# A change to a kernel

A Trainium2 kernel in Tile. Each change is traced through the code before it is run; then its result is given, and at the end why.

## The inputs

From the reference program:

~~~python
D_MODEL = 1024
BATCH = 1
SEQ = 256
DEPTH = 2
MIX_WIDTH = D_MODEL
CONV_WIDTH = MIX_WIDTH // 2
CONV_GROUPS = 4
CONV_WIN = 31
DN_WIDTH = MIX_WIDTH - CONV_WIDTH
DN_HEADS = 4
DN_HEAD_DIM = DN_WIDTH // DN_HEADS
SHORT_CONV = 4
CHUNK = 64
D_FF_DENSE = 2816
N_EXPERTS = 8
TOP_K = 2
D_FF_EXPERT = 3584
N_DENSE = (DEPTH + 1) // 2
N_MOE = DEPTH // 2
DEEPNORM_ALPHA = (2 * DEPTH) ** 0.25
DEEPNORM_BETA = (8 * DEPTH) ** -0.25
LN_EPS = 1e-5
RMS_EPS = 1e-6
L2_EPS = 1e-6
IN_SIZES = (CONV_WIDTH, CONV_WIDTH, DN_WIDTH, DN_WIDTH, DN_WIDTH, DN_WIDTH, DN_HEADS, DN_HEADS)
IN_COLS = sum(IN_SIZES)
IN_SPLITS = tuple(int(s) for s in np.cumsum(IN_SIZES)[:-1])
kernel_name = "hybrid_conformer_deltanet_deepnorm_moe"
_drawn_inputs = setup_inputs
def setup_inputs(seed: int = 0) -> dict:
    key = jax.random.key(seed)
    ks = jax.random.split(key, 24)
    f32 = jnp.float32
    nrm = lambda k, shape, scale: jax.random.normal(k, shape, f32) * scale
    dt = jnp.exp(jax.random.uniform(ks[8], (DEPTH, DN_HEADS), f32, np.log(1e-3), np.log(1e-1)))
    return {
        "x": nrm(ks[0], (BATCH, SEQ, D_MODEL), 1.0),
        "w_in": nrm(ks[1], (DEPTH, D_MODEL, IN_COLS), D_MODEL ** -0.5),
        "conv_dw_w": nrm(ks[2], (DEPTH, CONV_WIN, CONV_WIDTH), CONV_WIN ** -0.5),
        "conv_dw_b": nrm(ks[3], (DEPTH, CONV_WIDTH), 0.02),
        "conv_ln_g": 1.0 + nrm(ks[4], (DEPTH, CONV_WIDTH), 0.02),
        "conv_ln_b": nrm(ks[5], (DEPTH, CONV_WIDTH), 0.02),
        "short_conv_w": nrm(ks[6], (DEPTH, SHORT_CONV, 3 * DN_WIDTH), SHORT_CONV ** -0.5),
        "a_log": jnp.log(jax.random.uniform(ks[7], (DEPTH, DN_HEADS), f32, 1.0, 16.0)),
        "dt_bias": dt + jnp.log(-jnp.expm1(-dt)),
        "out_norm_g": 1.0 + nrm(ks[9], (DEPTH, DN_HEAD_DIM), 0.02),
        "w_out": nrm(ks[10], (DEPTH, MIX_WIDTH, D_MODEL), MIX_WIDTH ** -0.5 * DEEPNORM_BETA),
        "ln_mix_g": 1.0 + nrm(ks[11], (DEPTH, D_MODEL), 0.02),
        "ln_mix_b": nrm(ks[12], (DEPTH, D_MODEL), 0.02),
        "ffn_w_gate": nrm(ks[13], (N_DENSE, D_MODEL, D_FF_DENSE), D_MODEL ** -0.5),
        "ffn_w_up": nrm(ks[14], (N_DENSE, D_MODEL, D_FF_DENSE), D_MODEL ** -0.5),
        "ffn_w_down": nrm(ks[15], (N_DENSE, D_FF_DENSE, D_MODEL), D_FF_DENSE ** -0.5 * DEEPNORM_BETA),
        "router_w": nrm(ks[16], (N_MOE, D_MODEL, N_EXPERTS), D_MODEL ** -0.5),
        "moe_w_gate": nrm(ks[17], (N_MOE, N_EXPERTS, D_MODEL, D_FF_EXPERT), D_MODEL ** -0.5),
        "moe_w_up": nrm(ks[18], (N_MOE, N_EXPERTS, D_MODEL, D_FF_EXPERT), D_MODEL ** -0.5),
        "moe_w_down": nrm(ks[19], (N_MOE, N_EXPERTS, D_FF_EXPERT, D_MODEL), D_FF_EXPERT ** -0.5 * DEEPNORM_BETA),
        "ln_ffn_g": 1.0 + nrm(ks[20], (DEPTH, D_MODEL), 0.02),
        "ln_ffn_b": nrm(ks[21], (DEPTH, D_MODEL), 0.02),
    }
def setup_inputs(seed=0):
    import zlib
    import numpy as np
    out = dict(_drawn_inputs(seed))
    spreads = {}
    factors = {'conv_dw_b': 4.045, 'conv_ln_g': 5.105, 'conv_ln_b': 5.693, 'out_norm_g': 8.0}
    for name, (base, spread) in spreads.items():
        noise = np.random.default_rng([zlib.crc32(name.encode()), seed]).standard_normal(out[name].shape)
        drawn = base * np.exp(spread * noise) if base else spread * noise
        out[name] = __import__('jax').numpy.asarray(drawn.astype(out[name].dtype))
    for name, factor in factors.items():
        out[name] = (out[name] * factor).astype(out[name].dtype)
    return out
~~~

## The kernel

This version passes the check below. Parts that the changes do not touch are left out, as marked.

~~~python
from contextlib import ExitStack
import concourse.bass as bass
import concourse.tile as tile
from concourse import mybir
from concourse._compat import with_exitstack
F32 = mybir.dt.float32
F32R = mybir.dt.float32r
BF16 = mybir.dt.bfloat16
I32 = mybir.dt.int32
U32 = mybir.dt.uint32
AF = mybir.ActivationFunctionType
OP = mybir.AluOpType
PSUM = bass.MemoryType.PSUM
P = 128
T = 256
D = 1024
KD = 8
NH = 4
CT = 4
CW = 31
NE = 8
FF = 2816
FE = 3584
ALPHA = 4.0 ** 0.25
LEVELS = (16, 32, 64)
NPOOL = 12
# ... lines 27 to 33 stand in the diff
C_M16, C_EYE4, C_N = C_B16 + 128, C_B16 + 256, C_B16 + 384
S_DWW, S_DWB, S_LNG, S_LNB, S_SCW, S_ALOG, S_DTB = 0, 124, 128, 132, 136, 184, 188
S_N = 192
@with_exitstack
def tile_hybrid_trunk(ctx: ExitStack, tc: tile.TileContext, A: dict, out: bass.AP, stop=None):
    nc = tc.nc
    pe, act, dve, pool = nc.tensor, nc.scalar, nc.vector, nc.gpsimd
    const = ctx.enter_context(tc.tile_pool(name="const", bufs=1))
    stream = ctx.enter_context(tc.tile_pool(name="stream", bufs=2))
    acts = ctx.enter_context(tc.tile_pool(name="acts", bufs=1))
    tiny = ctx.enter_context(tc.tile_pool(name="tiny", bufs=2))
    xT = stream.tile([P, KD, T], F32, name="xT", tag="raw", bufs=RAW_BUFS)
    nc.sync.dma_start(xT, A["xt"])
    cst = stream.tile([P, C_N], F32, name="cst", tag="raw", bufs=RAW_BUFS)
    nc.scalar.dma_start(cst, A["cst"])
    small = const.tile([P, 2, S_N], F32, name="small")
    nc.scalar.dma_start(small, A["small"])
    wlog = stream.tile([P, 3, KD, 32], F32, name="wlog", tag="raw", bufs=RAW_BUFS)
    nc.scalar.dma_start(wlog, A["wlog"])
    xs = acts.tile([P, 2, D], F32, name="xs")
    nc.scalar.dma_start(xs, A["x"])
    ong = const.tile([P, 2, P], F32, name="ong")
    nc.scalar.dma_start(ong, bass.AP(tensor=A["on_g"].tensor, offset=A["on_g"].offset, ap=[[0, P], [P, 2], [1, P]]))
    keep = const.tile([P, 4, P], F32, name="keep")
    dve.tensor_copy(keep, cst[:, 0:4 * P].rearrange("p (a c) -> p a c", a=4))
    ident, triu, striu, iota = [keep[:, i] for i in range(4)]
    maskb = const.tile([P, len(LEVELS) + 3, P], BF16, name="maskb")
    dve.tensor_copy(maskb, cst[:, C_MASK:].rearrange("p (a c) -> p a c", c=P))
    mask = [maskb[:, i] for i in range(len(LEVELS))]
    b16, m16, eye4 = [maskb[:, len(LEVELS) + i] for i in range(3)]
    ident_a = const.tile([P, P], F32, name="ident_a")
    dve.tensor_scalar(ident_a, ident, ALPHA, None, op0=OP.mult)
    ones = const.tile([P, P], F32, name="ones")
    dve.memset(ones, 1.0)
    onesm = const.tile([P, P], F32, name="onesm")
    dve.memset(onesm, 1.0 / 512.0)
    eps6 = const.tile([P, 1], F32, name="eps6")
    dve.memset(eps6, 1e-6)
    identb = const.tile([P, P], BF16, name="identb")
    dve.tensor_copy(identb, ident)
    negm = const.tile([P, 2, NH, P], BF16, name="negm")
    for i, c in enumerate((C_NEGA, C_NEGL)):
# ... lines 76 to 81 stand in the diff
        h = const.tile(shape, F32R, name=name + "h")
        l = const.tile(shape, F32R, name=name + "l")
# ... lines 84 to 97 stand in the diff
        hi = stream.tile([P, 1024], F32R, name="whi", bufs=HL_BUFS)
        low = stream.tile([P, 1024], F32R, name="wlo", bufs=HL_BUFS)
        src = raw[:, i * 1024:(i + 1) * 1024]
        act.activation(hi, src, AF.Copy)
        eng.tensor_tensor(low, src, hi.bitcast(F32), op=OP.subtract)
        return hi, low
    def halves(ap, eng):
        raw = load_w(ap)
        for i in range(2):
            yield i, *split_half(raw, i, eng)
    def rsqrt(v, n, tag):
        y = tiny.tile([P, n], F32, name="rs_y" + tag)
        t = tiny.tile([P, n], F32, name="rs_t" + tag)
        dve.tensor_scalar(t.bitcast(I32), v.bitcast(I32), 1, None, op0=OP.logical_shift_right)
        dve.tensor_scalar(y.bitcast(I32), t.bitcast(I32), -1.0, float(0x5F3759DF), op0=OP.mult, op1=OP.add)
        for _ in range(3):
            dve.tensor_tensor(t, y, y, op=OP.mult)
            dve.scalar_tensor_tensor(t, t, -0.5, v, op0=OP.mult, op1=OP.mult)
            dve.scalar_tensor_tensor(y, t, 1.5, y, op0=OP.add, op1=OP.mult)
        return y
    def prod3(ps, ah, al, bh, bl, start, stop):
        pe.matmul(ps, ah, bh, start=start, stop=False, skip_group_check=True)
# ... lines 120 to 133 stand in the diff
        mv = tiny.tile([P, 2], F32, name="ln_mv")
        dve.bn_aggr(mv, st)
        v = tiny.tile([P, 1], F32, name="ln_v")
        dve.tensor_scalar(v, mv[:, 1:2], 1e-5, None, op0=OP.add)
        rstd = rsqrt(v, 1, "1")
        for hf in range(2):
            hs = slice(hf * 512, (hf + 1) * 512)
            dve.scalar_tensor_tensor(xs[:, tb, hs], rs[hf], mv[:, 0:1], gb[:, 0, hs], op0=OP.subtract, op1=OP.mult)
            dve.scalar_tensor_tensor(xs[:, tb, hs], xs[:, tb, hs], rstd, gb[:, 1, hs], op0=OP.mult, op1=OP.add)
            if last is not None:
                nc.sync.dma_start(last[:, hs], xs[:, tb, hs])
                continue
            pt = psum.tile([P, 4, P], F32, name="tr")
# ... lines 147 to 152 stand in the diff
        pl = psum.tile([32, T], F32, name="sm")
        for k in range(KD):
            prod3(pl, wh[:, k], wl[:, k], xTh[:, k], xTl[:, k], k == 0, k == KD - 1)
        ls = pl_.tile([32, T], F32, name=name + "_ls")
        dve.tensor_copy(ls, pl)
        pt = psum.tile([P, 2, 32], F32, name="sm")
        for tb in range(2):
            pe.transpose(pt[:, tb], ls[:, tb * P:(tb + 1) * P], ident[:32, :32])
        lg = pl_.tile([P, 2, 32], F32, name=name + "_lg")
        dve.tensor_copy(lg, pt)
        return lg
    def mixer(l):
        with tc.tile_pool(name="mix", bufs=1) as mx, tc.tile_pool(name="mixps", bufs=1, space=PSUM) as psum_:
            class PS:
                @staticmethod
                def tile(shape, dt, name):
# ... lines 169 to 175 stand in the diff
                return m[:, None, :].to_broadcast([P, n, P])
            def inproj(g):
                pp = psum.tile([P, 2, T], F32, name="mm")
                for hf, hi, lo in halves(A["win"][l, g], dve if g in LO_DVE else pool):
                    for m in range(2):
                        for kk in range(4):
                            k, c = 4 * hf + kk, slice(kk * 256 + m * P, kk * 256 + (m + 1) * P)
                            prod3(pp[:, m], hi[:, c], lo[:, c], xTh[:, k], xTl[:, k], k == 0 and m == 0, k == KD - 1)
                return pp
            hp = mx.tile([P, CT, T + CW - 1], F32, name="hp")
            dve.memset(hp[:, :, 0:CW - 1], 0.0)
            def glu(half, g):
                pg = inproj(g)
                sg = mx.tile([P, 2, T], F32, name="sg", tag="scacc", bufs=2)
                act.activation(sg, pg, AF.Tanh, scale=0.5)
                pv = inproj(g + 1)
                dve.scalar_tensor_tensor(hp[:, 2 * half:2 * half + 2, CW - 1:], sg, 1.0, pv, op0=OP.add, op1=OP.mult)
            def shortconv(g, base, dst):
                for half in range(2):
                    acc = mx.tile([P, 2, T], F32, name="scacc", bufs=2)
                    pp = inproj(g + half)
                    for m in range(2):
                        c = 2 * half + m
                        w = sm_[:, S_SCW + 4 * (base + c):S_SCW + 4 * (base + c) + 4]
                        act.activation(acc[:, m], pp[:, m], AF.Copy, scale=w[:, 3:4])
                        for s in (1, 2, 3):
                            dve.scalar_tensor_tensor(acc[:, m, s:], pp[:, m, :T - s], w[:, 3 - s:4 - s], acc[:, m, s:],
                                                     op0=OP.mult, op1=OP.add)
                    act.activation(dst[:, 2 * half:2 * half + 2], acc, AF.Silu)
            def logit_chain():
                lg = rowlogits(mx, psum, wlh[:, l], wll[:, l], "lg")
# ... lines 207 to 210 left out
                act.activation(eb, lg[:, :, 0:NH], AF.Exp, scale=-1.0)
                dve.tensor_tensor(ab, lg[:, :, NH:2 * NH], sm_[:, None, S_DTB:S_DTB + NH].to_broadcast([P, 2, NH]), op=OP.add)
                dve.scalar_tensor_tensor(ax, ab, -1.0, ab, op0=OP.mult, op1=OP.max)
                act.activation(ea, ax, AF.Exp, scale=-1.0)
                uu = mx.tile([P, 2, 2, NH], F32, name="uu")
                dve.tensor_scalar(uu[:, 0], eb, 1.0, None, op0=OP.add)
                dve.tensor_scalar(uu[:, 1], ea, 1.0, None, op0=OP.add)
# ... lines 218 to 220 left out
                dve.reciprocal(ru, uu)
                cr = mx.tile([P, 2, NH], F32, name="cr")
                dve.scalar_tensor_tensor(cr, uu[:, 1], -1.0, ea, op0=OP.add, op1=OP.subtract)
                dve.tensor_tensor(cr, cr, ru[:, 1], op=OP.mult)
                sp = mx.tile([P, 2, NH], F32, name="sp")
                dve.scalar_tensor_tensor(sp, ab, 0.0, lu[:, 1], op0=OP.max, op1=OP.add)
                dve.tensor_tensor(sp, sp, cr, op=OP.subtract)
                gg = mx.tile([P, 2, NH], F32, name="gg")
                dve.tensor_tensor(gg, sp, nega[:, l][:, None, :].to_broadcast([P, 2, NH]), op=OP.mult)
                pgc = psum.tile([P, 2, 2, NH], F32, name="sm")
                pe.matmul(pgc[:, 0], triu, gg, start=True, stop=True)
                pe.matmul(pgc[:, 1], ones, gg, start=True, stop=True)
# ... lines 233 to 235 left out
            kT = mx.tile([P, NH, T], F32, name="kT")
            qT = mx.tile([P, NH, T], F32, name="qT")
            vT = mx.tile([P, NH, T], F32, name="vT")
# ... lines 239 to 244 left out
            junk = mx.tile([P, NH, P], F32, name="junk", tag="dec", bufs=2)
            pks = []
            for tb in range(2):
                ts = slice(tb * P, (tb + 1) * P)
                pk = psum.tile([P, NH, P], F32, name="sm")
                for h in range(NH):
                    pe.matmul(pk[:, h], kT[:, h, ts], kT[:, h, ts], start=True, stop=True)
                    dve.scalar_tensor_tensor(junk[:, h], pk[:, h], 1.0, ident, op0=OP.mult, op1=OP.mult,
                                             accum_out=ssk[:, tb, h:h + 1])
                pks.append(pk)
# ... lines 255 to 258 left out
            dve.tensor_tensor(bA, lrk, gcum, op=OP.subtract)
            bL = mx.tile([P, 2, NH], F32, name="bL")
            dve.tensor_tensor(bL, lrk, gcum, op=OP.add)
            dve.tensor_tensor(bL, bL, lnu, op=OP.subtract)
            def decay(tb, which, col, bias):
                pd = psum.tile([P, NH, P], F32, name="sm")
# ... lines 265 to 276 left out
            Lx = mx.tile([P, NI, P], F32, name="X")
            dve.tensor_tensor(Lx, Lf, bc(m16), op=OP.mult)
            Lp = mx.tile([P, 16, NI], F32, name="Lp")
            dve.tensor_reduce(Lp.rearrange("p j i -> p i j"), Lx.rearrange("p i (b j) -> p i j b", j=16),
                              axis=mybir.AxisListType.X, op=OP.add)
# ... lines 282 to 299 left out
            for tb in range(2):
                pt = psum.tile([P, NH, P], F32, name="sm")
# ... lines 302 to 304 left out
            for lev in range(3):
                last = lev == 2
                Lm = mx.tile([P, NI, P], F32, name="Lm", bufs=2)
                pool.tensor_tensor(Lm, Lf, bc(mask[lev]), op=OP.mult)
                X = mx.tile([P, NI, P], F32, name="X")
                for tb in range(2):
                    hs = range(tb * NH, (tb + 1) * NH)
                    hsl = slice(tb * NH, (tb + 1) * NH)
                    px = psum.tile([P, NH, P], F32, name="sm")
# ... lines 314 to 316 left out
                    pe_ = psum.tile([P, NH, P], F32, name="sm")
# ... lines 318 to 321 left out
                        pd = psum.tile([P, NH, P], F32, name="sm")
# ... lines 323 to 331 left out
            for tb in range(2):
                ts = slice(tb * P, (tb + 1) * P)
                dec = decay(tb, 0, gcum, bA)
                pk = psum.tile([P, NH, P], F32, name="sm")
# ... lines 336 to 338 left out
            peg = psum.tile([P, NH, P], F32, name="sm")
# ... lines 340 to 353 left out
            for tb in range(2):
                pt = psum.tile([P, NH, P], F32, name="sm")
# ... lines 356 to 361 left out
            for tb in range(2):
                pt = psum.tile([P, NH, P], F32, name="sm")
# ... lines 364 to 366 left out
            pt = psum.tile([P, NH, P], F32, name="sm")
# ... lines 368 to 370 left out
            yTh, yTl = [[mx.tile([P, CT, T], F32R, name=n, tag=t, bufs=2 if t == "Lm" else 1) for t in ts]
                        for n, ts in (("yTh", ("Lm", "kT")), ("yTl", ("Lm", "vT")))]
            zg = mx.tile([P, 2, NH, P], F32, name="zg", tag="qT")
            def gate_out(tb, po):
# ... lines 375 to 381 left out
                pt = psum.tile([P, NH, P], F32, name="sm")
# ... lines 383 to 385 left out
                dst = (slice(None), slice(None), slice(tb * P, (tb + 1) * P))
                act.activation(yTh[1][dst], pt, AF.Copy)
                dve.tensor_tensor(yTl[1][dst], pt, yTh[1][dst].bitcast(F32), op=OP.subtract)
            u = mx.tile([P, 2, NH, P], F32, name="u", tag="Dm")
            SX = mx.tile([P, 2, NH, P], F32, name="SX", tag="X")
            S1, X2 = SX[:, 0], SX[:, 1]
            pu = psum.tile([P, NH, P], F32, name="sm")
            for h in range(NH):
                pe.matmul(pu[:, h], Em[:, h], vb[:, 0, h], start=True, stop=True)
            act.activation(u[:, 0], pu, AF.Copy)
            pS = psum.tile([P, NH, P], F32, name="sm")
            for h in range(NH):
                pe.matmul(pS[:, h], kd[:, h], u[:, 0, h], start=True, stop=True)
            act.activation(S1, pS, AF.Copy)
            px = psum.tile([P, NH, P], F32, name="sm")
            for h in range(NH):
                pe.matmul(px[:, h], kT[:, h, P:], S1[:, h], start=True, stop=True)
            for h in range(NH):
                dve.scalar_tensor_tensor(X2[:, h], px[:, h], sB[:, h:h + 1], vb[:, 1, h], op0=OP.mult, op1=OP.add)
            pu = psum.tile([P, NH, P], F32, name="sm")
            for h in range(NH):
                pe.matmul(pu[:, h], Em[:, NH + h], X2[:, h], start=True, stop=True)
            act.activation(u[:, 1], pu, AF.Copy)
            pz = [psum.tile([P, NH, P], F32, name="mm") for _ in range(2)]
            for g in range(2):
                for hf, hi, lo in halves(A["win"][l, 10 + g], pool):
                    for kk in range(2):
                        k, c = 4 * g + 2 * hf + kk, slice(kk * 512, (kk + 1) * 512)
                        for tb in range(2):
                            ts = slice(tb * P, (tb + 1) * P)
                            prod3(pz[tb].rearrange("p h c -> p (h c)"), xTh[:, k, ts], xTl[:, k, ts], hi[:, c], lo[:, c],
                                  k == 0, k == KD - 1)
            for tb in range(2):
                act.activation(zg[:, tb], pz[tb], AF.Silu)
                pool.tensor_tensor(zg[:, tb], zg[:, tb], ong[:, l][:, None, :].to_broadcast([P, NH, P]), op=OP.mult)
            po0 = psum.tile([P, NH, P], F32, name="sm")
# ... lines 422 to 424 left out
            po1 = psum.tile([P, NH, P], F32, name="sm")
# ... lines 426 to 429 left out
            cv = mx.tile([P, CT, T], F32, name="cv")
            cp = mx.tile([P, CT, T], F32, name="cp")
            for half in range(2):
                ca = psum.tile([P, 2, T], F32, name="ca")
                cs = slice(2 * half, 2 * half + 2)
                for j in range(CW - NPOOL, CW):
                    pr = cp[:, cs] if j == CW - NPOOL else mx.tile([P, 2, T], F32, name="pr", bufs=2)
                    for m in range(2):
                        c = 2 * half + m
                        act.activation(pr[:, m], hp[:, c, j:j + T], AF.Copy, scale=dwh[:, l, c * CW + j:c * CW + j + 1])
                    if j > CW - NPOOL:
                        pool.tensor_tensor(cp[:, cs], cp[:, cs], pr, op=OP.add)
                for m in range(2):
                    c = 2 * half + m
                    dve.tensor_scalar(ca[:, m], hp[:, c, 0:T], dwh[:, l, c * CW:c * CW + 1], sm_[:, S_DWB + c:S_DWB + c + 1],
                                      op0=OP.mult, op1=OP.add)
                    for j in range(1, CW - NPOOL):
                        dve.scalar_tensor_tensor(ca[:, m], hp[:, c, j:j + T], dwh[:, l, c * CW + j:c * CW + j + 1], ca[:, m],
                                                 op0=OP.mult, op1=OP.add)
                dve.tensor_tensor(cv[:, cs], ca, cp[:, cs], op=OP.add)
            pm = psum.tile([P, T], F32, name="sm")
            for c in range(CT):
                pe.matmul(pm, onesm, cv[:, c], start=(c == 0), stop=(c == CT - 1))
            dve.tensor_tensor(cv, cv, pm[:, None, :].to_broadcast([P, CT, T]), op=OP.subtract)
            csq = mx.tile([P, CT, T], F32, name="csq", tag="cp")
            act.activation(csq, cv, AF.Square)
            pvv = psum.tile([P, 2], F32, name="sm")
            for tb in range(2):
                for c in range(CT):
                    pe.matmul(pvv[:, tb:tb + 1], csq[:, c, tb * P:(tb + 1) * P], onesm[:, 0:1], start=(c == 0), stop=(c == CT - 1))
            cvar = mx.tile([P, 2], F32, name="cvar")
            dve.tensor_scalar(cvar, pvv, 1e-5, None, op0=OP.add)
            crs = rsqrt(cvar, 2, "2")
            prb = psum.tile([P, T], F32, name="sm")
            for tb in range(2):
                pe.transpose(prb[:, tb * P:(tb + 1) * P], crs[:, tb:tb + 1].to_broadcast([P, P]), ident)
            dve.tensor_tensor(cv, cv, prb[:, None, :].to_broadcast([P, CT, T]), op=OP.mult)
            for c in range(CT):
                act.activation(cv[:, c], cv[:, c], AF.Silu, scale=sm_[:, S_LNG + c:S_LNG + c + 1],
                               bias=sm_[:, S_LNB + c:S_LNB + c + 1])
            act.activation(yTh[0], cv, AF.Copy)
            dve.tensor_tensor(yTl[0], cv, yTh[0].bitcast(F32), op=OP.subtract)
# ... lines 472 to 489 stand in the diff
                @staticmethod
# ... lines 491 to 497 stand in the diff
                residual(tb, py[2 * tb:2 * tb + 2])
            hT = {}
            def gateup(f):
                pp = psum.tile([P, 2, T], F32, name="gu")
                for hf, hi, lo in halves(A["fgu"][f], dve):
                    for m in range(2):
                        for kk in range(4):
                            k, c = 4 * hf + kk, slice(kk * 256 + m * P, kk * 256 + (m + 1) * P)
                            prod3(pp[:, m], hi[:, c], lo[:, c], xTh[:, k], xTl[:, k], k == 0 and m == 0, k == KD - 1)
                sg = fx.tile([P, T], F32, name="sg")
                act.activation(sg, pp[:, 0], AF.Silu)
                dve.tensor_tensor(sg, sg, pp[:, 1], op=OP.mult)
                if f % 2 == 0:
                    hT["h"] = fx.tile([P, 2, T], F32R, name="hTh")
                    hT["l"] = fx.tile([P, 2, T], F32R, name="hTl")
                h, lo_ = hT["h"][:, f % 2], hT["l"][:, f % 2]
# ... lines 514 to 536 stand in the diff
            class PS:
                @staticmethod
# ... lines 539 to 584 stand in the diff
                pm = ex.tile([P, 2, P], F32, name="pm", bufs=2)
                for tb in range(2):
                    if base:
                        dve.tensor_scalar(pm[:, tb], iota, float(base), posm[:, tb, e:e + 1], op0=OP.add, op1=OP.is_equal)
                    else:
                        dve.tensor_scalar(pm[:, tb], iota, posm[:, tb, e:e + 1], None, op0=OP.is_equal)
                return pm
            def combine(e, pm, ysl):
                pt = psum.tile([P, 2, P], F32, name="sm")
                for tb in range(2):
                    pe.transpose(pt[:, tb], pm[:, tb], ident)
                pmT = ex.tile([P, 2, P], F32, name="pmT", bufs=2)
                dve.tensor_copy(pmT, pt)
                for tb in range(2):
                    for n in range(2):
                        pc = psum.tile([P, 512], F32, name="sm")
                        ns = slice(n * 512, (n + 1) * 512)
                        pe.matmul(pc, pmT[:, tb], ysl[:, ns], start=True, stop=True)
                        dve.scalar_tensor_tensor(acc[:, tb, ns], pc, comb[:, tb, e:e + 1], acc[:, tb, ns], op0=OP.mult, op1=OP.add)
            def dispatch(e):
                pm = onehot(e, 0)
                xh = ex.tile([P, KD, P], F32R, name="xeh", bufs=2)
# ... lines 607 to 615 stand in the diff
                return pm, xh, xl
            NJ = FE // 512
            def gateup(e, j, xh, xl):
                pg = psum.tile([P, 512], F32, name="gu")
                pu = psum.tile([P, 512], F32, name="gu")
                for kh in range(2):
                    for w, pp in (("mg", pg), ("mu", pu)):
                        for hf, hi, lo in halves(A[w][e, j, kh], dve):
                            for kk in range(2):
                                k, c = kh * 4 + hf * 2 + kk, slice(kk * 512, (kk + 1) * 512)
                                prod3(pp, xh[:, k], xl[:, k], hi[:, c], lo[:, c], k == 0, k == KD - 1)
                h = ex.tile([P, 512], F32, name="h", bufs=2)
                act.activation(h, pg, AF.Silu)
                dve.tensor_tensor(h, h, pu, op=OP.mult)
                return h
            def down(e, j, h, py):
                pt = psum.tile([P, 4, P], F32, name="sm")
                for k in range(4):
                    pe.transpose(pt[:, k], h[:, k * P:(k + 1) * P], ident)
                hh = ex.tile([P, 4, P], F32R, name="hh", bufs=2)
                hl = ex.tile([P, 4, P], F32R, name="hl", bufs=2)
                act.activation(hh, pt, AF.Copy)
                dve.tensor_tensor(hl, pt, hh.bitcast(F32), op=OP.subtract)
                for kh in range(2):
                    for kk, hi, lo in halves(A["md"][e, j, kh], dve):
                        for n in range(2):
                            c = slice(n * 512, (n + 1) * 512)
# ... lines 643 to 654 stand in the diff
                    ys[e] = [psum.tile([P, 512], F32, name="y") for _ in range(2)]
                down(e, j, h, ys[e])
                if j == NJ - 1:
                    finish(e, disp[e][0], ys[e])
            for e, j in steps:
                h = gateup(e, j, disp[e][1], disp[e][2])
                if j == NJ - 2 and e + 1 < NE:
                    disp[e + 1] = dispatch(e + 1)
                if pend:
# ... lines 664 to 674 stand in the diff
                            for tb in range(2):
                                pe.matmul(pt[:, k], xs[:, tb, (hf * 4 + k) * P:(hf * 4 + k + 1) * P], pm[:, tb], start=(tb == 0), stop=(tb == 1))
                        act.activation(xe[:, hf * 4:hf * 4 + 4], pt, AF.Copy)
                    py = [psum.tile([P, 512], F32, name="y") for _ in range(2)]
                    for j in range(NJ):
                        pg = psum.tile([P, 512], F32, name="gu")
                        pu = psum.tile([P, 512], F32, name="gu")
                        for kh in range(2):
                            for w, pp in (("mg", pg), ("mu", pu)):
                                raw = load_w(A[w][e, j, kh])
                                for kk in range(4):
                                    k = kh * 4 + kk
                                    pe.matmul(pp, xe[:, k], raw[:, kk * 512:(kk + 1) * 512], start=(k == 0), stop=(k == KD - 1))
                        h = ex.tile([P, 512], F32, name="h", bufs=2)
                        act.activation(h, pg, AF.Silu)
                        dve.tensor_tensor(h, h, pu, op=OP.mult)
# ... lines 691 to 697 stand in the diff
                            for kk in range(2):
                                for n in range(2):
                                    c = slice(kk * 1024 + n * 512, kk * 1024 + (n + 1) * 512)
                                    pe.matmul(py[n], hT[:, kh * 2 + kk], raw[:, c], start=(j == 0 and kh == 0 and kk == 0),
                                              stop=(j == NJ - 1 and kh == 1 and kk == 1))
                    finish(e, pm, py)
            for tb in range(2):
                token_ln(tb, [acc[:, tb, n * 512:(n + 1) * 512] for n in range(2)], gb, psum, last=out[tb])
    def dump():
        for tb in range(2):
            nc.sync.dma_start(out[tb], xs[:, tb])
    mixer(0)
    if stop == "mix0":
        return dump()
# ... lines 712 to 718 left out
def layout(inputs):
# ... lines 720 to 723 left out
    A = {}
    A["x"] = c(x.reshape(2, P, D).transpose(1, 0, 2))
    A["xt"] = c(x.T.reshape(KD, P, T).transpose(1, 0, 2))
    wi = g["w_in"]
    wk = wi.reshape(2, KD, P, -1).transpose(0, 2, 1, 3)
# ... lines 729 to 731 left out
    A["win"] = c(np.stack(parts, 1))
    wl = np.zeros((P, 3, KD, 32), np.float32)
    wl[:, 0:2, :, 0:8] = wk[:, :, :, 3072:3080].transpose(1, 0, 2, 3)
    wl[:, 2, :, 0:NE] = g["router_w"][0].reshape(KD, P, NE).transpose(1, 0, 2)
    A["wlog"] = wl
    wo = np.roll(g["w_out"].reshape(2, 4, 2, P, D), 2, axis=1) if DN_FIRST else g["w_out"]
    A["wout"] = c(wo.reshape(2, 4, 2, P, D).transpose(0, 1, 3, 2, 4).reshape(2, 4, P, 2048))
    fg = g["ffn_w_gate"][0].reshape(KD, P, FF // P, P).transpose(2, 1, 0, 3)
    fu = g["ffn_w_up"][0].reshape(KD, P, FF // P, P).transpose(2, 1, 0, 3)
    A["fgu"] = c(np.stack([fg, fu], 3).reshape(FF // P, P, 2048))
    A["fdn"] = c(g["ffn_w_down"][0].reshape(FF // 256, 2, P, D).transpose(0, 2, 1, 3).reshape(FF // 256, P, 2048))
    for n, s in (("mg", "moe_w_gate"), ("mu", "moe_w_up")):
        A[n] = c(g[s][0].reshape(NE, 2, 4, P, FE // 512, 512).transpose(0, 4, 1, 3, 2, 5).reshape(NE, FE // 512, 2, P, 2048))
    A["md"] = c(g["moe_w_down"][0].reshape(NE, FE // 512, 2, 2, P, D).transpose(0, 1, 2, 4, 3, 5).reshape(NE, FE // 512, 2, P, 2048))
    sm = np.zeros((P, 2, S_N), np.float32)
    sm[:, :, S_DWW:S_DWW + CT * CW] = g["conv_dw_w"].reshape(2, CW, CT, P).transpose(3, 0, 2, 1).reshape(P, 2, CT * CW)
    for s, n in ((S_DWB, "conv_dw_b"), (S_LNG, "conv_ln_g"), (S_LNB, "conv_ln_b")):
        sm[:, :, s:s + CT] = g[n].reshape(2, CT, P).transpose(2, 0, 1)
# ... lines 750 to 752 left out
    A["small"] = sm
    A["on_g"] = c(g["out_norm_g"])
    for n in ("ln_mix_g", "ln_mix_b", "ln_ffn_g", "ln_ffn_b"):
        A[n] = c(g[n])
# ... lines 757 to 765 left out
    for i, s in enumerate(LEVELS):
# ... lines 767 to 770 left out
    A["cst"] = cs
    return A
def kernel(**inputs):
# ... lines 774 to 778 left out
    out = nc.dram_tensor("out", (2, P, D), F32, kind="ExternalOutput").ap()
# ... lines 780 to 782 left out
    return r.results[0]["out"].reshape(1, T, D)
~~~

## The check

Each version is built for the chip and then run in the instruction-level simulator with its race detector on. The run must end, and the outputs must be finite and agree with the reference within bounds. A version can fail by a data race, a semaphore race, a deadlock, NaN or inf, wrong values, a read of memory that it has not written, or a refusal by the build. The simulator fills memory that was never written with NaN and refuses most reads of bytes that still belong to an earlier tile. Tile gives a tile its slot at its first write; tiles of one tag take their slots in the order in which the code first writes them, while other ready work may be reordered; a deadlock over slots is found when the kernel is built.

## Change 1, to the kernel above

~~~diff
--- before.py
+++ after.py
@@ -27,7 +27,8 @@
 LO_DVE = (0, 1)
 C_FIRST = True
 DN_FIRST = True
-RAW_BUFS = 6
+RAW_BUFS = 7
+RAW2 = 3
 HL_BUFS = 4
 C_ID, C_TRIU, C_STRIU, C_IOTA, C_NEGA, C_NEGL, C_MASK = 0, 128, 256, 384, 512, 640, 768
 C_B16 = C_MASK + 128 * len(LEVELS)
@@ -76,6 +77,7 @@
         dve.tensor_copy(negm[:, i], cst[:, c:c + P][:, None, :].to_broadcast([P, NH, P]))
     xTh = acts.tile([P, KD, T], F32R, name="xTh")
     xTl = acts.tile([P, KD, T], F32R, name="xTl")
+    hold = {}
     act.activation(xTh, xT, AF.Copy)
     dve.tensor_tensor(xTl, xT, xTh.bitcast(F32), op=OP.subtract)
     def split_small(name, src, shape):
@@ -84,14 +86,21 @@
         dve.tensor_copy(h, src)
         dve.tensor_tensor(l, src, h.bitcast(F32), op=OP.subtract)
         return h, l
-    wlh, wll = split_small("wlog", wlog, [P, 3, KD, 32])
+    wlh, wll = split_small("wlog", wlog[:, 0:2], [P, 2, KD, 32])
+    rwt = const.tile([P, KD, NE], F32, name="rwt")
+    dve.tensor_copy(rwt, wlog[:, 2, :, 0:NE])
     dwh = const.tile([P, 2, CT * CW], F32, name="dwh")
     dve.tensor_scalar(dwh, small[:, :, S_DWW:S_DWW + CT * CW], 0.5, None, op0=OP.mult)
     nega = const.tile([P, 2, NH], F32, name="nega")
     act.activation(nega, small[:, :, S_ALOG:S_ALOG + NH], AF.Exp)
     dve.tensor_scalar(nega, nega, -1.0, None, op0=OP.mult)
     def load_w(ap):
-        raw = stream.tile([P, 2048], F32, name="raw", bufs=RAW_BUFS)
+        n = hold.get("count", 0)
+        hold["count"] = n + 1
+        if "extra" in hold and n % (RAW_BUFS + RAW2) >= RAW_BUFS:
+            raw = hold["extra"].tile([P, 2048], F32, name="raw2", bufs=RAW2)
+        else:
+            raw = stream.tile([P, 2048], F32, name="raw", bufs=RAW_BUFS)
         nc.sync.dma_start(raw, ap)
         return raw
     def split_half(raw, i, eng):
@@ -120,14 +129,14 @@
         pe.matmul(ps, ah, bl, start=False, stop=False, skip_group_check=True)
         pe.matmul(ps, al, bh, start=False, stop=stop, skip_group_check=True)
     def load_gb(g, b, l):
-        t = acts.tile([P, 2, D], F32, name="lngb")
+        t = stream.tile([P, 2, D], F32, name="lngb", tag="raw", bufs=RAW_BUFS)
         for i, s in enumerate((g, b)):
-            nc.scalar.dma_start(t[:, i], bass.AP(tensor=s.tensor, offset=s.offset + l * D, ap=[[0, P], [1, D]]))
+            nc.sync.dma_start(t[:, i], bass.AP(tensor=s.tensor, offset=s.offset + l * D, ap=[[0, P], [1, D]]))
         return t
     def residual(tb, rs):
         for n in range(2):
             pe.matmul(rs[n], ident_a, xs[:, tb, n * 512:(n + 1) * 512], start=True, stop=False, skip_group_check=True)
-    def token_ln(tb, rs, gb, psum, last=None):
+    def token_ln(tb, rs, gb, psum, last=None, split=True):
         st = tiny.tile([P, 2, 6], F32, name="ln_st")
         for n in range(2):
             dve.bn_stats(st[:, n], rs[n])
@@ -147,6 +156,12 @@
             for k in range(4):
                 pe.transpose(pt[:, k], xs[:, tb, (hf * 4 + k) * P:(hf * 4 + k + 1) * P], ident)
             dst = (slice(None), slice(hf * 4, hf * 4 + 4), slice(tb * P, tb * P + P))
+            if not split:
+                if hf:
+                    dve.tensor_copy(hold["xTf"][dst], pt)
+                else:
+                    act.activation(hold["xTf"][dst], pt, AF.Copy)
+                continue
             act.activation(xTh[dst], pt, AF.Copy)
             dve.tensor_tensor(xTl[dst], pt, xTh[dst].bitcast(F32), op=OP.subtract)
     def rowlogits(pl_, psum, wh, wl, name):
@@ -169,7 +184,6 @@
                     name = {"tr": "sm"}.get(name, name)
                     return psum_.tile(shape, dt, name=name, bufs={"mm": 2, "sm": 4, "ca": 2}[name])
             psum = PS
-            gb = load_gb(A["ln_mix_g"], A["ln_mix_b"], l)
             sm_ = small[:, l]
             NI = 2 * NH
             def bc(m, n=NI):
@@ -472,18 +486,27 @@
             py = [psum.tile([P, 512], F32, name=n) for n in ("mm", "mm", "ca", "ca")]
             for tb in range(2):
                 residual(tb, py[2 * tb:2 * tb + 2])
+            def oproj(k, hi, lo, tb, n):
+                yk = (1 - k // CT) if DN_FIRST else k // CT
+                ts, c = slice(tb * P, (tb + 1) * P), slice(n * 512, (n + 1) * 512)
+                prod3(py[2 * tb + n], yTh[yk][:, k % CT, ts], yTl[yk][:, k % CT, ts], hi[:, c], lo[:, c], False, k == KD - 1)
+            tail = []
             for g in range(4):
                 for hf, hi, lo in halves(A["wout"][l, g], pool):
-                    k = 2 * g + hf
-                    yk = (1 - k // CT) if DN_FIRST else k // CT
+                    if g >= 2:
+                        tail.append((2 * g + hf, hi, lo))
+                        continue
                     for tb in range(2):
-                        ts = slice(tb * P, (tb + 1) * P)
                         for n in range(2):
-                            c = slice(n * 512, (n + 1) * 512)
-                            prod3(py[2 * tb + n], yTh[yk][:, k % CT, ts], yTl[yk][:, k % CT, ts], hi[:, c], lo[:, c],
-                                  False, k == KD - 1)
-            for tb in range(2):
-                token_ln(tb, py[2 * tb:2 * tb + 2], gb, psum)
+                            oproj(2 * g + hf, hi, lo, tb, n)
+            gb = load_gb(A["ln_mix_g"], A["ln_mix_b"], l)
+            if l:
+                hold["xTf"] = acts.tile([P, KD, T], F32, name="xTf", tag="xTh")
+            for tb in range(2):
+                for n in range(2):
+                    for k, hi, lo in tail:
+                        oproj(k, hi, lo, tb, n)
+                token_ln(tb, py[2 * tb:2 * tb + 2], gb, psum, split=l == 0)
     def ffn(l):
         with tc.tile_pool(name="ffn", bufs=2) as fx, tc.tile_pool(name="ffnps", bufs=1, space=PSUM) as psum_:
             class PS:
@@ -491,7 +514,6 @@
                 def tile(shape, dt, name):
                     return psum_.tile(shape, dt, name=name, bufs={"gu": 3, "y": 4, "tr": 1}[name])
             psum = PS
-            gb = load_gb(A["ln_ffn_g"], A["ln_ffn_b"], l)
             NF = FF // P
             py = [psum.tile([P, 512], F32, name="y") for _ in range(4)]
             for tb in range(2):
@@ -514,23 +536,25 @@
                 act.activation(h, sg, AF.Copy)
                 pool.tensor_tensor(lo_, sg, h.bitcast(F32), op=OP.subtract)
                 return hT["h"], hT["l"]
-            def down(g, h, lo_, last):
-                for kk, hi, lo in halves(A["fdn"][g], dve):
-                    for tb in range(2):
-                        ts = slice(tb * P, (tb + 1) * P)
-                        for n in range(2):
-                            c = slice(n * 512, (n + 1) * 512)
-                            prod3(py[2 * tb + n], h[:, kk, ts], lo_[:, kk, ts], hi[:, c], lo[:, c],
-                                  False, last and kk == 1)
-            pend = None
-            for g in range(NF // 2):
+            def down(kk, hi, lo, h, lo_, tb, n, last):
+                ts, c = slice(tb * P, (tb + 1) * P), slice(n * 512, (n + 1) * 512)
+                prod3(py[2 * tb + n], h[:, kk, ts], lo_[:, kk, ts], hi[:, c], lo[:, c], False, last)
+            NG = NF // 2
+            hs = []
+            for g in range(NG):
                 gateup(2 * g)
-                cur = gateup(2 * g + 1)
-                if pend is not None:
-                    down(g - 1, *pend, False)
-                pend = cur
-            down(NF // 2 - 1, *pend, True)
-            for tb in range(2):
+                hs.append(gateup(2 * g + 1))
+                if 1 <= g < NG - 1:
+                    for kk, hi, lo in halves(A["fdn"][g - 1], dve):
+                        for tb in range(2):
+                            for n in range(2):
+                                down(kk, hi, lo, *hs[g - 1], tb, n, False)
+            tail = [(kk, hi, lo, *hs[g]) for g in (NG - 2, NG - 1) for kk, hi, lo in halves(A["fdn"][g], dve)]
+            gb = load_gb(A["ln_ffn_g"], A["ln_ffn_b"], l)
+            for tb in range(2):
+                for n in range(2):
+                    for i, t in enumerate(tail):
+                        down(*t, tb, n, i == 3)
                 token_ln(tb, py[2 * tb:2 * tb + 2], gb, psum)
     def moe(l):
         with tc.tile_pool(name="moe", bufs=1) as ex, tc.tile_pool(name="moeps", bufs=1, space=PSUM) as psum_:
@@ -539,46 +563,49 @@
                 def tile(shape, dt, name):
                     return psum_.tile(shape, dt, name=name, bufs={"gu": 4, "y": 2, "sm": 2}[name])
             psum = PS
-            gb = load_gb(A["ln_ffn_g"], A["ln_ffn_b"], l)
-            lg = rowlogits(ex, psum, wlh[:, 2], wll[:, 2], "rt")
+            hold["extra"] = ex
+            xTf = hold["xTf"]
+            lg = psum.tile([P, 2, NE], F32, name="sm")
+            pp = psum.tile([P, 3, NE], F32, name="sm")
             mx8 = ex.tile([P, 2, 8], F32, name="mx8")
             ix8 = ex.tile([P, 2, 8], U32, name="ix8")
-            for tb in range(2):
-                dve.max(mx8[:, tb], lg[:, tb, 0:NE])
-                dve.max_index(ix8[:, tb], mx8[:, tb], lg[:, tb, 0:NE])
             ixf = ex.tile([P, 2, 2], F32, name="ixf")
-            dve.tensor_copy(ixf, ix8[:, :, 0:2])
+            sel2 = ex.tile([P, 2, 2, NE], F32, name="sel2")
+            sel = ex.tile([P, 2, NE], F32, name="sel")
+            posm = ex.tile([P, 2, NE], F32, name="posm")
+            for tb in range(2):
+                for k in range(KD):
+                    pe.matmul(lg[:, tb], xTf[:, k, tb * P:(tb + 1) * P], rwt[:, k], start=(k == 0), stop=(k == KD - 1))
+                dve.max(mx8[:, tb], lg[:, tb])
+                dve.max_index(ix8[:, tb], mx8[:, tb], lg[:, tb])
+                dve.tensor_copy(ixf[:, tb], ix8[:, tb, 0:2])
+                for j in range(2):
+                    dve.tensor_tensor(sel2[:, j, tb], iota[:, 0:NE], ixf[:, tb, j:j + 1].to_broadcast([P, NE]), op=OP.is_equal)
+                dve.tensor_tensor(sel[:, tb], sel2[:, 0, tb], sel2[:, 1, tb], op=OP.add)
+                for j in range(tb):
+                    pe.matmul(pp[:, tb], ones, sel[:, j], start=(j == 0), stop=False)
+                pe.matmul(pp[:, tb], striu, sel[:, tb], start=(tb == 0), stop=True)
+                dve.tensor_scalar(posm[:, tb], sel[:, tb], -1e4, 1e4, op0=OP.mult, op1=OP.add)
+                dve.tensor_tensor(posm[:, tb], posm[:, tb], pp[:, tb], op=OP.add)
             dv = ex.tile([P, 2], F32, name="dv")
-            dve.tensor_tensor(dv, mx8[:, :, 1], mx8[:, :, 0], op=OP.subtract)
             gt = ex.tile([P, 2, 2], F32, name="gt")
-            act.activation(gt[:, 1], dv, AF.Exp)
-            dve.tensor_scalar(gt[:, 0], gt[:, 1], 1.0, None, op0=OP.add)
-            dve.reciprocal(gt[:, 0], gt[:, 0])
-            dve.tensor_tensor(gt[:, 1], gt[:, 1], gt[:, 0], op=OP.mult)
-            sel2 = ex.tile([P, 2, 2, NE], F32, name="sel2")
             comb = ex.tile([P, 2, NE], F32, name="comb")
-            sel = ex.tile([P, 2, NE], F32, name="sel")
             cm = ex.tile([P, 2, NE], F32, name="cm")
-            for j in range(2):
-                dve.tensor_tensor(sel2[:, j], iota[:, None, 0:NE].to_broadcast([P, 2, NE]),
-                                  ixf[:, :, j:j + 1].to_broadcast([P, 2, NE]), op=OP.is_equal)
-            dve.tensor_tensor(sel, sel2[:, 0], sel2[:, 1], op=OP.add)
-            dve.tensor_tensor(comb, sel2[:, 0], gt[:, 0][:, :, None].to_broadcast([P, 2, NE]), op=OP.mult)
-            dve.tensor_tensor(cm, sel2[:, 1], gt[:, 1][:, :, None].to_broadcast([P, 2, NE]), op=OP.mult)
-            dve.tensor_tensor(comb, comb, cm, op=OP.add)
-            pp = psum.tile([P, 3, NE], F32, name="sm")
-            pe.matmul(pp[:, 0], striu, sel[:, 0], start=True, stop=True)
-            pe.matmul(pp[:, 1], ones, sel[:, 0], start=True, stop=False)
-            pe.matmul(pp[:, 1], striu, sel[:, 1], start=False, stop=True)
-            pe.matmul(pp[:, 2], ones, sel[:, 0], start=True, stop=False)
-            pe.matmul(pp[:, 2], ones, sel[:, 1], start=False, stop=True)
-            posm = ex.tile([P, 2, NE], F32, name="posm")
-            dve.tensor_scalar(posm, sel, -1e4, 1e4, op0=OP.mult, op1=OP.add)
-            dve.tensor_tensor(posm, posm, pp[:, 0:2], op=OP.add)
             cnt = ex.tile([P, 1], F32, name="cnt")
-            dve.tensor_reduce(cnt, pp[:, 2], axis=mybir.AxisListType.X, op=OP.max)
             cnti = ex.tile([P, 1], I32, name="cnti")
-            dve.tensor_copy(cnti, cnt)
+            def gates():
+                dve.tensor_tensor(dv, mx8[:, :, 1], mx8[:, :, 0], op=OP.subtract)
+                act.activation(gt[:, 1], dv, AF.Exp)
+                dve.tensor_scalar(gt[:, 0], gt[:, 1], 1.0, None, op0=OP.add)
+                dve.reciprocal(gt[:, 0], gt[:, 0])
+                dve.tensor_tensor(gt[:, 1], gt[:, 1], gt[:, 0], op=OP.mult)
+                dve.tensor_tensor(comb, sel2[:, 0], gt[:, 0][:, :, None].to_broadcast([P, 2, NE]), op=OP.mult)
+                dve.tensor_tensor(cm, sel2[:, 1], gt[:, 1][:, :, None].to_broadcast([P, 2, NE]), op=OP.mult)
+                dve.tensor_tensor(comb, comb, cm, op=OP.add)
+                pe.matmul(pp[:, 2], ones, sel[:, 0], start=True, stop=False)
+                pe.matmul(pp[:, 2], ones, sel[:, 1], start=False, stop=True)
+                dve.tensor_reduce(cnt, pp[:, 2], axis=mybir.AxisListType.X, op=OP.max)
+                dve.tensor_copy(cnti, cnt)
             acc = ex.tile([P, 2, D], F32, name="macc")
             dve.tensor_scalar(acc, xs, ALPHA, None, op0=OP.mult)
             def onehot(e, base):
@@ -607,9 +634,10 @@
                 xl = ex.tile([P, KD, P], F32R, name="xel", bufs=2)
                 for hf in range(2):
                     pt = psum.tile([P, 4, P], F32, name="sm")
-                    for k in range(4):
-                        for tb in range(2):
-                            pe.matmul(pt[:, k], xs[:, tb, (hf * 4 + k) * P:(hf * 4 + k + 1) * P], pm[:, tb], start=(tb == 0), stop=(tb == 1))
+                    for tb in range(2):
+                        for k in range(4):
+                            pe.matmul(pt[:, k], xs[:, tb, (hf * 4 + k) * P:(hf * 4 + k + 1) * P], pm[:, tb],
+                                      start=(tb == 0 and k == 0), stop=(tb == 1), skip_group_check=True)
                     s = slice(hf * 4, hf * 4 + 4)
                     act.activation(xh[:, s], pt, AF.Copy)
                     dve.tensor_tensor(xl[:, s], pt, xh[:, s].bitcast(F32), op=OP.subtract)
@@ -643,12 +671,13 @@
                             prod3(py[n], hh[:, kh * 2 + kk], hl[:, kh * 2 + kk], hi[:, c], lo[:, c],
                                   j == 0 and kh == 0 and kk == 0, j == NJ - 1 and kh == 1 and kk == 1)
             def finish(e, pm, py):
-                ysl = ex.tile([P, D], F32, name="ysl", bufs=2)
+                ysl = ex.tile([P, D], F32, name="ysl", bufs=1)
                 for n in range(2):
                     act.activation(ysl[:, n * 512:(n + 1) * 512], py[n], AF.Copy)
                 combine(e, pm, ysl)
             steps = [(e, j) for e in range(NE) for j in range(NJ)]
             disp, ys = {0: dispatch(0)}, {}
+            gates()
             pend = None
             def do_down(e, j, h):
                 if j == 0:
@@ -664,11 +693,13 @@
                     do_down(*pend)
                 pend = (e, j, h)
             do_down(*pend)
+            gb = load_gb(A["ln_ffn_g"], A["ln_ffn_b"], l)
+            del hold["extra"]
             rv = nc.values_load(cnti[0:1, 0:1], min_val=0, max_val=T)
             with tc.If(rv > P):
                 for e in range(NE):
                     pm = onehot(e, P)
-                    xe = ex.tile([P, KD, P], F32, name="xef", bufs=1)
+                    xe = ex.tile([P, KD, P], F32, name="xef", tag="xeh", bufs=2)
                     for hf in range(2):
                         pt = psum.tile([P, 4, P], F32, name="sm")
                         for k in range(4):
@@ -691,7 +722,7 @@
                         pt = psum.tile([P, 4, P], F32, name="sm")
                         for k in range(4):
                             pe.transpose(pt[:, k], h[:, k * P:(k + 1) * P], ident)
-                        hT = ex.tile([P, 4, P], F32, name="hTf", bufs=1)
+                        hT = ex.tile([P, 4, P], F32, name="hTf", tag="hh", bufs=2)
                         act.activation(hT, pt, AF.Copy)
                         for kh in range(2):
                             raw = load_w(A["md"][e, j, kh])
~~~

### Trace

1. Hunks in order.
- `RAW_BUFS` 6→7, `RAW2 = 3`; dict `hold`.
- `wlh/wll` shrink to `[P,2,KD,32]`; new const `rwt`.
- `load_w` alternates tags `raw` and `raw2` (pool `ex`).
- `load_gb` moves `lngb` into tag `raw`, sync queue.
- `token_ln(split=False)` writes `xTf` (tag `xTh`).
- Mixer and ffn: late `gb`, deferred `tail` matmuls holding four `whi/wlo` tiles.
- Moe: router per `tb` into PSUM `lg`, `pp` (tag `sm`, 2 bufs); `gates()` deferred.
- `dispatch` loop order and flags; `ysl` bufs 1; `gates()` after `dispatch(0)`; `gb` before the `If`; `xef`, `hTf` retagged.

2. SBUF per partition. The Trainium skill, SBUF — State Buffer, gives about 208 KiB usable. Outer pools: `raw` +8192 B, `lngb` −8192 B, `wlh+wll` 6144→4096 B, `rwt` +256 B; net −1792 B, so mixer and ffn do not grow. `lngb` is 2·1024·4 = 8192 B, equal to a `raw` slot. Moe pool: `raw2` +24576, `ysl` −4096, `xef` −4096, `hTf` −2048, `rt_ls` −1024, `rt_lg` −256. Totals in moe: stream 56 + 16 + 16 = 88 KiB; acts 8+8+8 = 24; const about 17; moe: `macc` 8, `xeh` 8, `xel` 8, `h` 4, `hh` 4, `hl` 4, `ysl` 4, `pm` 2, `pmT` 2, `raw2` 24, small tiles about 1, together 69. Sum about 198 KiB plus `tiny`, roughly 9 KiB under the limit. It fits.

3. `rwt`: `dve.tensor_copy(rwt, wlog[:, 2, :, 0:NE])` reads what `wl[:, 2, :, 0:NE] = router_w` filled, after the DMA into `wlog`. `logit_chain` uses `wlh[:, l]` with l in 0, 1, inside the new dim of 2.

4. Mixer tail. Does holding `tail` exceed `HL_BUFS = 4`? g=2,3 with hf=0,1 give k=4..7: four `whi` and four `wlo` tiles, exactly the slot count. k=4 takes the slot of k=0, whose `oproj` matmuls were issued in the loop and need only `yTh/yTl` and the residual. No fifth split is written before the tail is consumed. `gb` needs a `raw` slot; a `raw` tile is released after `split_half`, which does not depend on `gb`. `residual` has `start=True` per bank, every `oproj` has `start=False`, and k=7 is last with stop. `py` are four separate banks (mm, mm, ca, ca); `token_ln` transposes use `sm`. No cycle forms.

5. `xTf` shares tag `xTh` in `acts` (1 buf), both 8192 B. The first write is in `token_ln` of mixer(1). `xTh` is last read by `pz` in that mixer; `split=l == 0` skips the `xTh` writes, and moe no longer calls `rowlogits`; the final `token_ln` has `last=out[tb]` and continues before the transposes. tb 0,1 × hf 0,1 cover `dst` k 0..7, columns 0..255, so the router reads only written bytes.

6. Ffn tail. NG = 11. In-loop downs run at g=1..9 for `fdn[0..8]`; tail covers 9 and 10; all eleven are covered. `hTh/hTl` have 2 bufs. `hs[g]` takes the slot of `hs[g-2]`, whose down ran in trip g−1: `hs[10]` follows `hs[8]`, downed at g=9. The tail holds `hs[9]`, `hs[10]` and four hi/lo pairs, all within their counts. `i == 3` marks the last matmul group.

7. Router PSUM flags. The Trainium skill, PSUM — Partial Sum Buffer, states that a start clears the written-bits of the whole bank, and a matmul without start adds where set and overwrites where clear. `lg[:,0]` finishes before `lg[:,1]` starts; data is kept. `pp[:,0]`: `range(0)` is empty, `striu` with start and stop. `pp[:,1]`: `ones·sel[:,0]` start (j==0), `striu·sel[:,1]` adds. Values equal the old ones. `dve.max` and `max_index` read one PSUM tensor input each, which VectorE may do.

8. `dispatch` flags. `pt` is 4·128·4 = 2048 B, one bank. tb0,k0 start clears the bank; k1..3 find clear bits and overwrite; tb1 finds set bits and adds. The result is correct, and `skip_group_check=True` is present.

9. Does tag `sm` (2 slots) suffice now that `gates()` follows `dispatch(0)`? First-write order: `lg` (slot A), `pp` (slot B), `pt` hf0, `pt` hf1. `pp` stays live until `dve.tensor_reduce(cnt, pp[:, 2], ...)` in `gates()`. `lg` is last read by `max_index` at tb=1; `gates()` reads `mx8` and `sel2`, not `lg`. So slot A frees, and `pt` hf0 takes it. `pt` hf1 needs a free slot: hf0 is released after `act.activation(xh[:, s], pt, ...)` and `dve.tensor_tensor(xl[:, s], pt, ...)`, neither of which depends on `gates()`. The pool description allots from a free pool, so hf1 takes A again. Under a strict rotation hf1 would want B; the `pp[:, 2]` matmuls are not first writes and depend on nothing in `dispatch(0)`, and the reduce reads only their result, so they are ready work that may be moved ahead. Both readings free a slot without a cycle.

10. `gates()` outputs: `comb` is first read in `combine`, reached through `finish` at j=6, after `gates()` in code; `cnti` is read by `values_load` later still. The start on `pp[:, 2]` clears bits only, and `posm` has its values from `pp[:,0:2]` either way.

11. `load_w` counter. Loads before moe: 16 + 33 + 16 = 65 if each mixer loads 12 `win` and 4 `wout` groups (some calls are left out). With 65, n%10 = 5, 6 go to `raw`, 7..9 to `raw2`, then seven to `raw`. Each tile is consumed by its own split in issue order on sync, so any phase works. `del hold["extra"]` sends the `If` loads to `raw`.

12. `ysl` with 1 buf: `finish(e)` writes it and `combine(e)` reads it; the next write comes seven steps later and waits on matmuls already issued. `pm` keeps 2 bufs: `dispatch(e+1)` at j=5 while `pm(e)` is live, `pm(e-1)` released at step (e,0).

13. `gb` across the `If`. It holds one of seven `raw` slots from before the block until the final `token_ln`; inside, each `raw` is read by four matmuls and released, so six slots rotate. The rotation in steps 4 and 6 never passes a live `gb`, here it does: under free-pool allotment the held slot is skipped, and under strict rotation the seventh load would wait on `token_ln` behind the block, a build deadlock. The scheduler is described as allotting from a free pool. `xef` (4096 B) and `hTf` (2048 B) match `xeh`, `hh` in size with `bufs=2`, and those tags are idle after `do_down(*pend)`; each is fully written before its matmuls. With 512 picks over 8 experts the mean count is 64, so `rv > P` is likely false at run time.

14. Weighing. No certain fault appears. The possible ones, in order met: a slot cycle on `sm` in moe (step 9), one on `raw` around the `If` (step 13), a builder objection to the retags. The riskiest new access is `pt` hf1 while `pp` is live; it is closed by `dve.max_index(ix8[:, tb], mx8[:, tb], lg[:, tb])` being the last read of `lg`, which frees a slot. The version is expected to pass.

Verdict before the run: it passes the check (chance of passing: 73 in 100).

### Result

The version deadlocked.

~~~text
DeadlockException: Deadlock detected!
Tile raw_14016 (needed by I-13987, BassTileConditionalBlock from kernel.py::699) is waiting for a slot of tag 'raw' (without tag= or offset=, a tile's tag is its name) of pool 'stream' (bufs=7); only 1 of that tag's slots is held (by lngb_13970), but this control-flow block can't start until as many are free as its body uses.
If the tiles on a line above must be live at the same time, raise bufs= for their tag or give some of them another tag.
  line 811, in kernel: with tile.TileContext(nc) as tc:
~~~

## Trying a fix

The message says that the conditional block I-13987 needs slots of tag `raw`, whose count is 7, while `lngb_13970` holds one; `raw_14016` is the tile it waits for. The body loads four gate/up tiles and two `md` tiles per `j`: 6 x 7 x 8 = 336 `raw` tiles, enough to use all seven slots. They must be free before the block starts. The change put `load_gb` on that tag before `tc.If`, but `gb` is read only by the final `token_ln`, after the block, so neither can proceed. Step 13 weighed slots rotating inside the body, not the block's demand at entry. The repair can keep `lngb` from being live across the block. Loading it after the `If` needs no more space, whereas raising `RAW_BUFS` would also raise what the body can use. The mixer and ffn loads cross no printed `If`.

~~~diff
--- before.py
+++ after.py
@@ -694,5 +694,4 @@
                 pend = (e, j, h)
             do_down(*pend)
-            gb = load_gb(A["ln_ffn_g"], A["ln_ffn_b"], l)
             del hold["extra"]
             rv = nc.values_load(cnti[0:1, 0:1], min_val=0, max_val=T)
@@ -733,4 +732,5 @@
                                               stop=(j == NJ - 1 and kh == 1 and kk == 1))
                     finish(e, pm, py)
+            gb = load_gb(A["ln_ffn_g"], A["ln_ffn_b"], l)
             for tb in range(2):
                 token_ln(tb, [acc[:, tb, n * 512:(n + 1) * 512] for n in range(2)], gb, psum, last=out[tb])
~~~

At the block's entry every earlier `raw` tile can be released by its own split, so all seven slots come free; `lngb` is first written after the body's matmuls release theirs. The SBUF total is unchanged. The retagged `xef` and `hTf` ask for two slots of `xeh` and `hh`, whose earlier tiles end with `do_down(*pend)`. What remains is a fault behind the deadlock, such as a race or a space refusal, which seems less likely than a pass. Chance of passing: 86 in 100.

The patched version passed the check.

The run confirms that keeping this `lngb` from being live across the block, by first writing it after the block, removes the deadlock, with `raw` still at 7; no chip run was made. The patch cures it and gives up the `gb` load's overlap with the experts and the block. No other printed place needs it. One claim is false: "every earlier `raw` tile can be released by its own split". `xT`, `cst`, `wlog` and earlier `lngb` tiles go through no `split_half`; their own readers free them.

## Why change 1 failed

The deciding rule comes from the message: a control-flow block does not start until as many slots of a tag are free as its body uses. That the body could rotate through fewer slots does not help: the slots must be free before the block starts.

Before the change `gb` also lived across the block, but `acts.tile([P, 2, D], F32, name="lngb")` gave it a tag that the body never draws from.

On a chip. The build stops while the instructions are being ordered, so no program exists and nothing reaches a chip.

The trace in hindsight. Step 13 stood at the right place and closed wrongly: "so six slots rotate" and "under free-pool allotment the held slot is skipped". It weighed only free-pool allotment against strict rotation and assumed, unchecked, that the block could start with one `raw` slot held, although here all seven must be free before it starts. The remark that `rv > P` is likely false had no bearing on a build-time deadlock.

Step 14 repeated the error in "No certain fault appears" and named `pt` as the riskiest access; the `sm` lines of step 9 and the retags stand unchanged in the patched version, which passed. Step 2 overstated const: the printed tiles sum to 15364 B, about 15 KiB, not 17, so the total is near 196 KiB.

To carry over. When a change retags or moves a tile so that it is written before a `tc.If` and read after it, check whether the block's body allocates from the same tag. The slots held across the block by tiles that its body does not use and the slots that its body uses must together not exceed `bufs`. A body whose loads can use all `bufs` slots, as here, leaves none for such a tile to hold; a body that uses fewer can still deadlock if too many are held.
